# A change to a kernel

A Trainium2 kernel in Tile for eight cores. Each change is traced through the code before it is run; then its result is given, and at the end why.

## The inputs

From the reference program:

~~~python
D_MODEL = 2048
BATCH = 1
SEQ = 512
DEPTH = 1
CHUNK = 64
N_MIXERS = 2
EPS = 1e-6
SSM_EXPAND = 2
D_INNER = SSM_EXPAND * D_MODEL
SSM_HEADDIM = 64
SSM_HEADS = D_INNER // SSM_HEADDIM
SSM_GROUPS = 8
SSM_HEADS_PER_GROUP = SSM_HEADS // SSM_GROUPS
SSM_STATE = 128
SSM_CONV = 4
SSD_CHUNK = CHUNK
CONV_DIM = D_INNER + 2 * SSM_GROUPS * SSM_STATE
SSM_IN = D_INNER + CONV_DIM + SSM_HEADS
DT_MIN = 1e-3
DT_MAX = 1e-1
POOL_EXPAND = 2
D_POOL = POOL_EXPAND * D_MODEL
POOL_WINDOWS = (2, 4, 8, 16)
POOL_GROUPS = len(POOL_WINDOWS)
POOL_GROUP_DIM = D_POOL // POOL_GROUPS
kernel_name = "hybrid_ssd_multiscale_pool_trunk"
_drawn_inputs = setup_float32
def setup_float32(seed: int = 0) -> dict:
    key = jax.random.key(0)
    ks = jax.random.split(key, 20)
    n_a = (DEPTH + N_MIXERS - 1) // N_MIXERS
    n_b = DEPTH // N_MIXERS
    f32 = jnp.float32
    x = jax.random.normal(ks[0], (BATCH, SEQ, D_MODEL), f32)
    ln_g = 1.0 + 0.05 * jax.random.normal(ks[1], (DEPTH, D_MODEL), f32)
    final_g = 1.0 + 0.05 * jax.random.normal(ks[2], (D_MODEL,), f32)
    ssm_w_in = jax.random.normal(ks[3], (n_a, D_MODEL, SSM_IN), f32) * D_MODEL ** -0.5
    ssm_conv_w = jax.random.normal(ks[4], (n_a, SSM_CONV, CONV_DIM), f32) * SSM_CONV ** -0.5
    ssm_conv_b = 0.01 * jax.random.normal(ks[5], (n_a, CONV_DIM), f32)
    u_dt = jax.random.uniform(ks[6], (n_a, SSM_HEADS), f32)
    dt0 = jnp.exp(u_dt * (np.log(DT_MAX) - np.log(DT_MIN)) + np.log(DT_MIN))
    ssm_dt_bias = dt0 + jnp.log(-jnp.expm1(-dt0))
    ssm_a_log = jnp.log(jax.random.uniform(ks[7], (n_a, SSM_HEADS), f32, 1.0, 16.0))
    ssm_d = 1.0 + 0.1 * jax.random.normal(ks[8], (n_a, SSM_HEADS), f32)
    ssm_norm_g = 1.0 + 0.05 * jax.random.normal(ks[9], (n_a, D_INNER), f32)
    ssm_w_out = jax.random.normal(ks[10], (n_a, D_INNER, D_MODEL), f32) * D_INNER ** -0.5
    pool_w_in = jax.random.normal(ks[11], (n_b, D_MODEL, 2 * D_POOL), f32) * D_MODEL ** -0.5
    pool_w_group = jax.random.normal(ks[12], (n_b, POOL_GROUPS, POOL_GROUP_DIM, POOL_GROUP_DIM), f32) * POOL_GROUP_DIM ** -0.5
    pool_scale = 1.0 + 0.1 * jax.random.normal(ks[13], (n_b, D_POOL), f32)
    pool_w_out = jax.random.normal(ks[14], (n_b, D_POOL, D_MODEL), f32) * D_POOL ** -0.5
    return {"x": x, "ln_g": ln_g, "final_g": final_g,
            "ssm_w_in": ssm_w_in, "ssm_conv_w": ssm_conv_w, "ssm_conv_b": ssm_conv_b,
            "ssm_dt_bias": ssm_dt_bias, "ssm_a_log": ssm_a_log, "ssm_d": ssm_d,
            "ssm_norm_g": ssm_norm_g, "ssm_w_out": ssm_w_out,
            "pool_w_in": pool_w_in, "pool_w_group": pool_w_group,
            "pool_scale": pool_scale, "pool_w_out": pool_w_out}
def setup_float32(seed=0):
    import zlib
    import numpy as np
    out = dict(_drawn_inputs(seed))
    spreads = {}
    factors = {'ssm_conv_b': 5.767}
    for name, (base, spread) in spreads.items():
        noise = np.random.default_rng([zlib.crc32(name.encode()), seed]).standard_normal(out[name].shape)
        drawn = base * np.exp(spread * noise) if base else spread * noise
        out[name] = __import__('jax').numpy.asarray(drawn.astype(out[name].dtype))
    for name, factor in factors.items():
        out[name] = (out[name] * factor).astype(out[name].dtype)
    return out
def setup_inputs():
    return {k: jnp.asarray(v).astype(jnp.bfloat16) for k, v in setup_float32(0).items()}
~~~

## The kernel

This version passes the check below.

~~~python
from concourse import bass, mybir
BF = mybir.dt.bfloat16
F32 = mybir.dt.float32
ALU = mybir.AluOpType
ACTF = mybir.ActivationFunctionType
AX = mybir.AxisListType
EPS = 1e-6
D = 2048
T = 512
DI = 4096
KT = 16
W8 = ("core_a", "core_b", "hbm")
def input_shard_spec():
    return {
        "ssm_dt_bias": (None, W8),
        "ssm_a_log": (None, W8),
        "ssm_d": (None, W8),
        "ssm_norm_g": (None, W8),
        "ssm_w_out": (None, W8, None),
    }
def kernel(tc, ins, outs):
    nc = tc.nc
    out = outs[0]
    x = ins["x"]
    w_in = ins["ssm_w_in"]
    conv_w = ins["ssm_conv_w"]
    conv_b = ins["ssm_conv_b"]
    V, S, G, PE, SY = nc.vector, nc.scalar, nc.gpsimd, nc.tensor, nc.sync
    gpid = nc.gpsimd.partition_id()
    with tc.tile_pool(name="cst", bufs=1) as cst, \
         tc.tile_pool(name="wk", bufs=2) as wk, \
         tc.tile_pool(name="dram", bufs=1, space=bass.MemoryType.DRAM) as dram, \
         tc.tile_pool(name="ps", bufs=4, space=bass.MemoryType.PSUM) as ps:
        with tc.manual_schedule(engines={mybir.EngineType.PE, mybir.EngineType.Pool, mybir.EngineType.DVE, mybir.EngineType.Activation, mybir.EngineType.SP}):
            def sb(name, shape, dt=BF, tag=None):
                return cst.tile(shape, dt, name=name, tag=tag or name)
            def pA(name):
                return ps.tile([128, 512], F32, name=name, tag="A")
            def pB(name, shape=(128, 512), dt=F32):
                return ps.tile(list(shape), dt, name=name, tag="B")
            prow1 = sb("prow1", [16, 128])
            prow = sb("prow", [34, 128])
            hb = sb("hb", [128, 3, 8])
            xt = sb("xt", [128, 4, D], tag="t1")
            xv = x[0].rearrange("(a p) d -> p a d", p=128)
            wv = w_in[0].rearrange("(k p) n -> p k n", p=128)
            w_bc = sb("w_bc", [128, KT, 256])
            w_x = sb("w_x", [128, KT, 512], tag="t2")
            w_z = sb("w_z", [128, KT, 512])
            w_dt = sb("w_dt", [128, KT, 8])
            w_o = sb("w_o", [128, 4, D])
            S.dma_start(out=xt[:, :, 0:256], in_=xv[:, :, 0:256])
            SY.dma_start(out=prow1[:], in_=ins["ln_g"][0].rearrange("(k f) -> k f", f=128))
            pid = nc.sync.partition_id()
            def load_x(kg):
                SY.dma_start(out=xt[:, :, 512 * kg:512 * kg + 512], in_=xv[:, :, 512 * kg:512 * kg + 512])
            def load_wx(k0, k1):
                SY.dma_start(out=w_x[:, k0:k1, :], in_=wv[:, k0:k1, bass.ds(pid * 512 + 4096, 512)])
            load_wx(0, 2)
            SY.dma_start(out=xt[:, :, 256:512], in_=xv[:, :, 256:512])
            load_wx(2, 4)
            for kg in range(1, 4):
                load_x(kg)
                load_wx(4 * kg, 4 * kg + 4)
            for i, n in enumerate(("ssm_a_log", "ssm_dt_bias", "ssm_d")):
                SY.dma_start(out=hb[:, i, :], in_=ins[n][0:1, :].partition_broadcast(128))
            SY.dma_start(out=prow[30:34, :], in_=ins["ssm_norm_g"][0].rearrange("(k f) -> k f", f=128))
            SY.dma_start(out=w_dt[:], in_=wv[:, :, bass.ds(pid * 8 + 10240, 8)])
            for i in range(2):
                for kg in range(2):
                    ks = slice(8 * kg, 8 * kg + 8)
                    SY.dma_start(out=w_bc[:, ks, 128 * i:128 * i + 128],
                                 in_=wv[:, ks, bass.ds(pid * 128 + 8192 + 1024 * i, 128)])
            for kg in range(4):
                ks = slice(4 * kg, 4 * kg + 4)
                SY.dma_start(out=w_z[:, ks, :], in_=wv[:, ks, bass.ds(pid * 512, 512)])
            wov = ins["ssm_w_out"][0].rearrange("(k p) n -> p k n", p=128)
            for k in range(4):
                SY.dma_start(out=w_o[:, k, :], in_=wov[:, k, :])
            fg = sb("fg", [128, 256])
            xres = sb("xres", [128, 4, 256])
            for b in range(8):
                ps16, bs = slice(16 * b, 16 * b + 16), slice(256 * b, 256 * b + 256)
                SY.dma_start(out=fg[ps16, :], in_=ins["final_g"][bs].unsqueeze(0).partition_broadcast(16))
                SY.dma_start(out=xres[ps16, :, :],
                             in_=x[0].rearrange("(c q) d -> q c d", q=128)[bass.ds(pid * 16, 16), :, bs])
            ones = sb("ones", [128, 128])
            ident = sb("ident", [128, 128])
            U = sb("U", [128, 128])
            warm = sb("warm", [128, 512])
            V.memset(warm[:], 0.0)
            S.preload_act_table_set("natural_log_exp_and_others")
            G.memset(ones[:], 1.0)
            G.affine_select(out=ident[:], in_=ones[:], pattern=[[-1, 128]], compare_op=ALU.is_equal,
                            fill=0.0, base=0, channel_multiplier=1)
            for t in range(4):
                G.dma_start(out=prow[4 * t:4 * t + 4, :],
                            in_=conv_w[0, t, bass.ds(gpid * 512, 512)].rearrange("(k f) -> k f", f=128))
            G.dma_start(out=prow[16:20, :], in_=conv_w[0, :, bass.ds(gpid * 128 + 4096, 128)])
            G.dma_start(out=prow[20:24, :], in_=conv_w[0, :, bass.ds(gpid * 128 + 5120, 128)])
            G.dma_start(out=prow[24:28, :], in_=conv_b[0, bass.ds(gpid * 512, 512)].rearrange("(k f) -> k f", f=128))
            G.dma_start(out=prow[28:29, :], in_=conv_b[0:1, bass.ds(gpid * 128 + 4096, 128)])
            G.dma_start(out=prow[29:30, :], in_=conv_b[0:1, bass.ds(gpid * 128 + 5120, 128)])
            G.affine_select(out=U[:], in_=ones[:], pattern=[[1, 128]], compare_op=ALU.is_ge,
                            fill=0.0, base=0, channel_multiplier=-1)
            Ls = sb("Ls", [128, 128])
            G.affine_select(out=Ls[:], in_=ones[:], pattern=[[-1, 128]], compare_op=ALU.is_gt,
                            fill=0.0, base=0, channel_multiplier=1)
            epsc = sb("epsc", [128, 1], F32)
            G.memset(epsc[:], EPS)
            sel = sb("sel", [128, 2, 16])
            selz = sb("selz", [128, 3, 16])
            s16 = sb("s16", [128, 16], F32)
            comb = sb("comb", [128, 8, 16], F32)
            def consts():
                V.tensor_reduce(out=s16[:], in_=ident[:].rearrange("q (r p) -> q p r", p=16), axis=AX.X, op=ALU.add)
                V.memset(selz[:], 0.0)
                V.tensor_copy(sel[:, 0, :], s16[:])
                V.tensor_copy(sel[:, 1, :], s16[:])
                V.tensor_copy(selz[:, 1, :], s16[:])
                V.tensor_scalar(comb[:, 0, :], s16[:], 1.0 / D, None, ALU.mult)
                V.tensor_copy(comb[:, 1:8, :], comb[:, 0:1, :].to_broadcast([128, 7, 16]))
            wps = pB("wps")
            for _ in range(5):
                PE.matmul(wps[:], warm[:, 0:128], warm[:], start=True, stop=True)
            p1 = pB("p1", (128, 16), BF)
            PE.transpose(p1[:], prow1[:], ident[0:16, 0:16])
            lng = sb("lng", [128, 16], F32)
            V.tensor_copy(lng[:], p1[:])
            for _ in range(1):
                PE.matmul(wps[:], warm[:, 0:128], warm[:], start=True, stop=True)
            def taps(i):
                if i < 4:
                    return [cwh[:, 4 * t + i:4 * t + i + 1] for t in range(4)], cwh[:, 24 + i:25 + i]
                o = 16 + 4 * (i - 4)
                return [cwh[:, o + t:o + t + 1] for t in range(4)], cwh[:, 28 + i - 4:29 + i - 4]
            hT = sb("hT", [128, KT, T])
            accs = [pA("accx") for _ in range(4)]
            ssq = sb("ssq", [128, 4, 4], F32)
            xsq = sb("xsq", [128, 512], BF)
            xsq2 = sb("xsq2", [128, 512], BF)
            def stats(kg):
                for a in range(4):
                    xa = xt[:, a, 512 * kg:512 * kg + 512]
                    if a % 2 == 0:
                        S.activation(xsq[:], xa, ACTF.Square, accum_out=ssq[:, a, kg:kg + 1])
                    else:
                        V.scalar_tensor_tensor(xsq2[:], xa, 1.0, xa, ALU.mult, ALU.mult,
                                               accum_out=ssq[:, a, kg:kg + 1])
            pc = sb("pc", [128, 34], F32)
            cwh = sb("cwh", [128, 30], F32)
            rhl = sb("rhl", [128, 2, 4])
            rb_ps = pB("rb_ps")
            def rstd_bcast():
                for a in range(4):
                    for i in range(2):
                        PE.matmul(rb_ps[:, 128 * a:128 * a + 128], rhl[:, i, a:a + 1].to_broadcast([128, 128]), ident[:],
                                  start=(i == 0), stop=(i == 1))
            rstd = sb("rstd", [128, 4], F32)
            rstd_b = sb("rstd_b", [128, T], F32)
            rstd_h = sb("rstd_h", [128, T], F32)
            def xT(k):
                tp = pB("tp", (128, 512), BF)
                for a in range(4):
                    PE.transpose(tp[:, 128 * a:128 * a + 128], xt[:, a, 128 * k:128 * k + 128], ident[:])
                if k % 2 == 1:
                    S.activation(hT[:, k, :], tp[:], ACTF.Copy, scale=lng[:, k:k + 1])
                else:
                    V.tensor_scalar(hT[:, k, :], tp[:], lng[:, k:k + 1], None, ALU.mult)
            def xmm(k, i):
                PE.matmul(accs[i][:], w_x[:, k, 128 * i:128 * i + 128], hT[:, k, :], start=(k == 0), stop=(k == KT - 1))
            def token_rstd():
                V.tensor_reduce(out=rstd[:], in_=ssq[:], axis=AX.X, op=ALU.add)
                S.activation(rstd[:], rstd[:], ACTF.Ln, scale=1.0 / D, bias=epsc[:])
                S.activation(rstd[:], rstd[:], ACTF.Exp, scale=-0.5)
                V.tensor_copy(rhl[:, 0, :], rstd[:])
                V.tensor_tensor(rhl[:, 1, :], rstd[:], rhl[:, 0, :], ALU.subtract)
            hbf = sb("hbf", [128, 3, 8], F32)
            aneg = sb("aneg", [128, 8], F32)
            Dc = sb("Dc", [128, 4], F32)
            def params():
                pp = pB("pp", (128, 34), BF)
                PE.transpose(pp[:], prow[:], ident[0:34, 0:34])
                V.tensor_copy(pc[:], pp[:])
                V.tensor_scalar(cwh[:], pc[:, 0:30], 0.5, None, ALU.mult)
                V.tensor_copy(hbf[:], hb[:])
                S.activation(aneg[:], hbf[:, 0, :], ACTF.Exp)
                V.tensor_scalar(aneg[:], aneg[:], -1.0, None, ALU.mult)
                for h in range(2):
                    V.tensor_copy(Dc[64 * h:64 * h + 64, :], hbf[64 * h:64 * h + 64, 2, h::2])
            lead = {0: [0, 1], 1: [2, 3], 3: [4], 4: [5], 5: [6], 6: [7, 8], 7: [9], 8: [10, 11], 9: [12], 10: [13, 14], 11: [15]}
            for k in range(12):
                for t in lead.get(k, []):
                    xT(t)
                for i in range(4):
                    xmm(k, i)
                if k in (3, 5, 7, 9):
                    stats((k - 3) // 2)
                if k == 4:
                    consts()
                if k == 8:
                    params()
                if k == 10:
                    token_rstd()
            rstd_bcast()
            V.tensor_copy(rstd_b[:], rb_ps[:])
            for k in range(12, 16):
                xmm(k, 0)
            xs = [sb(f"xs{i}", [128, T]) for i in range(6)]
            xsD = sb("xsD", [128, 4, T])
            class Conv:
                def __init__(self, i):
                    self.i = i
                    self.w, self.b = taps(i)
                def xr(self, acc):
                    self.x = wk.tile([128, T + 4], BF, name="xr")
                    V.memset(self.x[:, 0:3], 0.0)
                    V.tensor_tensor(self.x[:, 3:3 + T], acc[:], rstd_b[:], ALU.mult)
                    self.t0 = wk.tile([128, T], F32, name="t0")
                    S.activation(self.t0[:], self.x[:, 0:T], ACTF.Identity, bias=self.b, scale=self.w[0])
                def s(self, t):
                    V.scalar_tensor_tensor(self.t0[:], self.x[:, t:t + T], self.w[t], self.t0[:], ALU.mult, ALU.add)
                def th(self):
                    self.h = wk.tile([128, T], F32, name="th")
                    S.activation(self.h[:], self.t0[:], ACTF.Tanh)
                def fin(self):
                    V.scalar_tensor_tensor(xs[self.i][:], self.h[:], 1.0, self.t0[:], ALU.add, ALU.mult)
                def skip(self):
                    S.activation(xsD[:, self.i, :], xs[self.i][:], ACTF.Copy, scale=Dc[:, self.i:self.i + 1])
            cx = [Conv(i) for i in range(4)]
            cB, cC = Conv(4), Conv(5)
            Bm, Cm = xs[4], xs[5]
            cx[0].xr(accs[0])
            dps = pB("dps", (128, 4, 8))
            for c in range(4):
                for k in range(KT):
                    PE.matmul(dps[:, c, :], hT[:, k, 128 * c:128 * c + 128], w_dt[:, k, :],
                              start=(k == 0), stop=(k == KT - 1))
            d1 = sb("d1", [128, 4, 8], F32)
            d2 = sb("d2", [128, 4, 8], F32)
            dtv = sb("dtv", [128, 4, 8], F32)
            abf = sb("abf", [128, 4, 8])
            cx[0].s(1)
            V.tensor_tensor(d1[:], dps[:], rstd[:].unsqueeze(2).to_broadcast([128, 4, 8]), ALU.mult)
            V.tensor_tensor(d1[:], d1[:], hbf[:, 1, :].unsqueeze(1).to_broadcast([128, 4, 8]), ALU.add)
            V.scalar_tensor_tensor(d2[:], d1[:], -1.0, d1[:], ALU.mult, ALU.min)
            S.activation(d2[:], d2[:], ACTF.Exp)
            S.activation(d2[:], d2[:], ACTF.Ln, bias=1.0)
            cx[0].s(2)
            V.scalar_tensor_tensor(dtv[:], d1[:], 0.0, d2[:], ALU.max, ALU.add)
            for k in range(12, 16):
                xmm(k, 1)
            cx[0].s(3)
            V.tensor_tensor(abf[:], dtv[:], aneg[:].unsqueeze(1).to_broadcast([128, 4, 8]), ALU.mult)
            cx[0].th()
            cx[1].xr(accs[1])
            for k in range(12, 16):
                xmm(k, 2)
            cx[2].xr(accs[2])
            cx[0].fin()
            for k in range(12, 16):
                xmm(k, 3)
            ewl = sb("ewl", [128, 2, 4, 8], F32)
            wts = sb("wts", [128, 6, 8], F32)
            cbm = sb("cbm", [128, 4, 128])
            Bt = sb("Bt", [128, 4, 128])
            Wl = [sb(f"Wl{c}", [128, 8, 128]) for c in range(2)]
            def decay_pre1():
                for c in range(2):
                    G.tensor_tensor(Wl[c][:], Ls[:].unsqueeze(1).to_broadcast([128, 8, 128]),
                                    abf[:, c, :].unsqueeze(2).to_broadcast([128, 8, 128]), ALU.mult)
            ecr = sb("ecr", [24, 128])
            ecd = dram.tile([24, 128], BF, name="ecd")
            ec = sb("ec", [128, 24 * 128])
            cst32 = sb("cst32", [24, 128], F32)
            cs3 = sb("cs3", [128, 16], F32)
            csd = dram.tile([16, 128], F32, name="csd")
            csb = sb("csb", [128, 16 * 128], F32)
            def decay_cs():
                cps = pB("cps", (128, 3, 32))
                ab32 = abf[:].rearrange("p c r -> p (c r)")
                PE.matmul(cps[:, 0, :], Ls[:], ab32, start=True, stop=True)
                PE.matmul(cps[:, 1, :], ones[:], ab32, start=True, stop=True)
                PE.matmul(cps[:, 2, :], U[:], ab32, start=True, stop=True)
                cst = pB("cst", (24, 128))
                PE.matmul(cst[:], abf[:, 1:4, :].rearrange("p c r -> p (c r)"), U[:], start=True, stop=True)
                S.activation(ewl[:].rearrange("p a c r -> p a (c r)"), cps[:, 0:2, :], ACTF.Exp)
                S.activation(ecr[:], cst[:], ACTF.Exp)
                S.copy(cst32[:], cst[:])
                S.copy(cs3[:], cps[:, 2, 16:32])
                SY.dma_start(out=ecd[:, :], in_=ecr[:])
                SY.dma_start(out=csd[:, :], in_=cst32[8:24, :])
                SY.dma_start(out=ec[:], in_=ecd[:, :].rearrange("r l -> (r l)").unsqueeze(0).partition_broadcast(128))
                SY.dma_start(out=csb[:], in_=csd[:, :].rearrange("r l -> (r l)").unsqueeze(0).partition_broadcast(128))
            def decayS(c, eng):
                for r in range(8 * c - 16, 8 * c - 8):
                    eng.tensor_scalar(csb[:, 128 * r:128 * r + 128], csb[:, 128 * r:128 * r + 128], cs3[:, r:r + 1], 0.0,
                                      ALU.subtract, ALU.min)
            def decayE(c):
                decs[c] = M[c]
                S.activation(decs[c][:].rearrange("p r l -> p (r l)"), csb[:, 1024 * (c - 2):1024 * (c - 1)], ACTF.Exp)
            def state_weights():
                V.tensor_copy(wts[:, 0, :], ewl[:, 0, 0, :])
                V.tensor_copy(wts[:, 2, :], ewl[:, 0, 1, :])
                V.tensor_copy(wts[:, 5, :], ewl[:, 0, 2, :])
                V.tensor_tensor(wts[:, 1, :], ewl[:, 0, 0, :], ewl[:, 1, 1, :], ALU.mult)
                V.tensor_tensor(wts[:, 3:5, :], wts[:, 1:3, :], ewl[:, 1, 2:3, :].to_broadcast([128, 2, 8]), ALU.mult)
            def decay_pre2():
                cbp = pB("cbp", (128, 4, 128))
                for c in range(4):
                    sl = slice(128 * c, 128 * c + 128)
                    PE.matmul(cbp[:, c, :], Bm[:, sl], Cm[:, sl], start=True, stop=True)
                btp = pB("btp", (128, 4, 128), BF)
                for c in range(4):
                    PE.transpose(btp[:, c, :], Bm[:, 128 * c:128 * c + 128], ident[:])
                S.copy(Bt[:], btp[:])
                V.tensor_tensor(cbm[:], cbp[:], U[:].unsqueeze(1).to_broadcast([128, 4, 128]), ALU.mult)
            M = [sb(f"M{c}", [128, 8, 128]) for c in range(4)]
            Ce = [None] + [sb(f"Ce{c}", [128, 8, 128]) for c in range(1, 4)]
            decs = {}
            def decayA(c, h):
                if h == 0:
                    decs[c] = sb(f"dec{c}", [128, 8, 128])
                hs = slice(4 * h, 4 * h + 4)
                sg = pB("sg", (128, 4, 128))
                for q in range(4):
                    PE.matmul(sg[:, q, :], Wl[c][:, 4 * h + q, :], U[:], start=True, stop=True)
                S.activation(decs[c][:, hs, :], sg[:], ACTF.Exp)
            def decayM(c, eng=G):
                eng.tensor_tensor(M[c][:], decs[c][:], cbm[:, c, :].unsqueeze(1).to_broadcast([128, 8, 128]), ALU.mult)
            def decayB(c, eng=V):
                eng.tensor_tensor(Ce[c][:], ec[:, 1024 * (c - 1):1024 * c].rearrange("p (r l) -> p r l", r=8),
                                Cm[:, 128 * c:128 * c + 128].unsqueeze(1).to_broadcast([128, 8, 128]), ALU.mult)
            xdt = sb("xdt", [128, 4, 4, 128])
            xdw = sb("xdw", [128, 6, 4, 128])
            def xpose(i):
                xp = pB("xp", (128, 4, 2, 64), BF)
                for c in range(4):
                    PE.transpose(xp[:, c].rearrange("p h d -> p (h d)"), xs[i][:, 128 * c:128 * c + 128], ident[:])
                V.tensor_tensor(xdt[:, :, i, :].rearrange("p c (h d) -> p c h d", h=2), xp[:],
                                dtv[:, :, 2 * i:2 * i + 2].unsqueeze(3).to_broadcast([128, 4, 2, 64]), ALU.mult)
                for v, n in ((0, 1), (1, 2), (3, 3)):
                    G.tensor_tensor(xdw[:, v:v + n, i, :].rearrange("p c (h d) -> p c h d", h=2),
                                    xdt[:, 0:n, i, :].rearrange("p c (h d) -> p c h d", h=2),
                                    wts[:, v:v + n, 2 * i:2 * i + 2].unsqueeze(3).to_broadcast([128, n, 2, 64]), ALU.mult)
            def proj(w, i, name, alloc, mid={}):
                acc = alloc(name)
                for k in range(KT):
                    if k in mid:
                        mid[k]()
                    PE.matmul(acc[:], w[:, k, 128 * i:128 * i + 128], hT[:, k, :], start=(k == 0), stop=(k == KT - 1))
                return acc
            def zproj(c, mid={}):
                acc = pA("accz")
                sl = slice(128 * c, 128 * c + 128)
                for i in range(4):
                    for k in range(KT):
                        if (i, k) in mid:
                            mid[i, k]()
                        PE.matmul(acc[:, 128 * i:128 * i + 128], w_z[:, k, 128 * i:128 * i + 128], hT[:, k, sl],
                                  start=(k == 0), stop=(k == KT - 1))
                return acc
            us = [sb(f"us{c}", [128, 4, 128]) for c in range(4)]
            sq = [sb(f"sq{c}", [128, 4, 128]) for c in range(4)]
            sz = sb("sz", [128, 4, 4, 128])
            zt = {}
            def gate_zA(c, acc):
                zr = wk.tile([128, 4, 128], BF, name="zr")
                V.tensor_tensor(zr[:], acc[:].rearrange("p (i l) -> p i l", i=4),
                                rstd_h[:, 128 * c:128 * c + 128].unsqueeze(1).to_broadcast([128, 4, 128]), ALU.mult)
                zt[c] = zr
                if c < 3:
                    gate_zT(c)
            def gate_zT(c):
                th = wk.tile([128, 4, 128], BF, name="zth")
                S.activation(th[:], zt[c][:], ACTF.Tanh)
                zt[c] = zt[c], th
            def gate_zB(c):
                zr, th = zt[c]
                V.scalar_tensor_tensor(sz[:, c], th[:], 1.0, zr[:], ALU.add, ALU.mult)
            Sb = [None] + [sb(f"Sb{c}", [128, 8, 64]) for c in range(1, 4)]
            def states():
                v = 0
                for c in range(1, 4):
                    up = pB("up")
                    for e in range(c):
                        PE.matmul(up[:], Bt[:, e, :], xdw[:, v].rearrange("p a b -> p (a b)"), start=(e == 0), stop=(e == c - 1))
                        v += 1
                    S.copy(Sb[c][:].rearrange("p r d -> p (r d)"), up[:])
            def ychunk(c):
                yp = pA("yp")
                for i in range(4):
                    for h in range(2):
                        r = 2 * i + h
                        o = yp[64 * h:64 * h + 64, 128 * i:128 * i + 128]
                        PE.matmul(o, xdt[:, c, i, 64 * h:64 * h + 64], M[c][:, r, :], start=True, stop=(c == 0))
                        if c > 0:
                            PE.matmul(o, Sb[c][:, r, :], Ce[c][:, r, :], start=False, stop=True)
                yD = wk.tile([128, 4, 128], BF, name="yD")
                sl = slice(128 * c, 128 * c + 128)
                V.tensor_tensor(yD[:], yp[:].rearrange("p (i l) -> p i l", i=4), xsD[:, :, sl], ALU.add)
                yDs[c] = yD
            yDs = {}
            def gate_y(c):
                V.tensor_tensor(us[c][:], yDs[c][:], sz[:, c], ALU.mult)
                S.activation(sq[c][:], us[c][:], ACTF.Square)
            def pair(a, b, t):
                a.s(t)
                b.s(t)
            wb = [w_bc[:, :, 128 * i:128 * i + 128] for i in range(2)]
            decay_pre1()
            G.tensor_scalar(w_o[:, 0, :], w_o[:, 0, :], pc[:, 30:31], None, ALU.mult)
            pair(cx[1], cx[2], 1)
            aB = proj(wb[0], 0, "accbc", pA, {8: decay_cs})
            cx[0].skip()
            cx[1].s(2)
            state_weights()
            cx[2].s(2)
            decayA(0, 0)
            cx[1].s(3)
            cx[1].th()
            cx[2].s(3)
            cx[2].th()
            cx[1].fin()
            cB.xr(aB)
            cx[2].fin()
            cx[3].xr(accs[3])
            def m1():
                decayA(0, 1)
            def m2():
                decayA(1, 0)
                cx[1].skip()
                pair(cB, cx[3], 1)
            aC = proj(wb[1], 0, "accbc", pA, {4: m1, 10: m2})
            xpose(0)
            pair(cB, cx[3], 2)
            def m3():
                decayA(1, 1)
                S.mul(rstd_h[:], rstd_b[:], 0.5)
            def m4():
                xpose(1)
                cB.s(3)
                cB.th()
                cx[3].s(3)
                cx[3].th()
                cC.xr(aC)
            def m5():
                cB.fin()
                cx[3].fin()
                cx[2].skip()
                cC.s(1)
            z0 = zproj(0, {(0, 12): m3, (1, 12): m4, (3, 0): m5})
            xpose(2)
            decayS(2, G)
            cC.s(2)
            cC.s(3)
            cC.th()
            gate_zA(0, z0)
            cC.fin()
            def m6():
                cx[3].skip()
            def m7():
                xpose(3)
                gate_zB(0)
            def m8():
                decay_pre2()
                decayE(2)
                decayM(0, V)
                decayM(1)
                decayB(2, G)
                decayM(2)
            z1 = zproj(1, {(1, 0): m6, (2, 4): m7})
            gate_zA(1, z1)
            def m9():
                V.tensor_scalar(w_o[:, 3, :], w_o[:, 3, :], pc[:, 33:34], None, ALU.mult)
            def m10():
                V.tensor_scalar(w_o[:, 2, :], w_o[:, 2, :], pc[:, 32:33], None, ALU.mult)
                for h in range(2):
                    hs = slice(1024 * h, 1024 * h + 1024)
                    S.activation(w_o[:, 1, hs], w_o[:, 1, hs], ACTF.Copy, scale=pc[:, 31:32])
            z2 = zproj(2, {(1, 0): m8, (1, 12): m9, (2, 12): m10})
            ychunk(0)
            gate_y(0)
            decayB(1)
            states()
            gate_zA(2, z2)
            gate_zB(1)
            gate_zB(2)
            decayB(3)
            S.preload_act_table_set("natural_log_exp_and_others")
            WD = D + 2
            recv = sb("recv", [128, 4, WD], tag="t2")
            every = sb("every", [128, 4, D], tag="t1")
            ssg = sb("ssg", [128, 4, 8], F32)
            fins = [sb(f"fin{c}", [128, 256]) for c in range(4)]
            with tc.collective(replica_groups=[list(range(8))],
                               shared_outs=[recv[:], every[:], ssg[:]], sems=16) as cc:
                selv = sel[:].rearrange("q a b -> q (a b)")
                selh = [selz[:, 1:3, :].rearrange("q a b -> q (a b)"), selz[:, 0:2, :].rearrange("q a b -> q (a b)")]
                pts = {}
                fs = {}
                incs = {}
                def send(c, lo, hi, last):
                    inc = cc.remote_dma_broadcast_einops(recv[:, c, lo:hi], pts[c][:, lo:hi], remote_sem=cc.sems[8 if c == 3 and last else c],
                                                         rearrange="R (S p) f -> S (R p) f")
                    if c == 3 and last:
                        cc.wait_inc(cc.sems[8], inc, acquire=[recv[:, c, lo:hi]])
                        return
                    incs[c] = incs.get(c, 0) + inc
                    if last:
                        cc.wait_inc(cc.sems[c], incs[c], acquire=[recv[:, c, 0:D] if c == 3 else recv[:, c, :]])
                def outproj(c, n, hook=None, hook2=None):
                    if n == 0:
                        pts[c] = wk.tile([128, WD], BF, name="pt")
                    pt = pts[c]
                    if n == (1 if c == 3 else 2):
                        sp = pB("sp", (128, 1))
                        for k in range(4):
                            PE.matmul(sp[:], sq[c][:, k, :], ones[:, 0:1], start=(k == 0), stop=(k == 3))
                        V.tensor_copy(pt[:, D:D + 1], sp[:])
                        V.tensor_tensor(pt[:, D + 1:D + 2], sp[:], pt[:, D:D + 1], ALU.subtract)
                    if c == 3 and n == 3:
                        for h in range(2):
                            op = pA("op")
                            cs_ = slice(1536 + 256 * h, 1792 + 256 * h)
                            for k in range(4):
                                PE.matmul(op[:, 0:256], us[c][:, k, :], w_o[:, k, cs_], start=(k == 0), stop=(k == 3))
                            if h == 0:
                                hook()
                            (S.copy if h == 0 else V.tensor_copy)(pt[:, cs_], op[:, 0:256])
                        hook2()
                    else:
                        op = pA("op")
                        for k in range(4):
                            PE.matmul(op[:], us[c][:, k, :], w_o[:, k, 512 * n:512 * n + 512], start=(k == 0), stop=(k == 3))
                            if k == 1 and hook:
                                hook()
                        (S.copy if n % 2 == 0 else V.tensor_copy)(pt[:, 512 * n:512 * n + 512], op[:])
                    if n == 1:
                        send(c, 0, 1024, False)
                        if c == 3:
                            inc = cc.remote_dma_broadcast_einops(recv[:, c, D:D + 2], pt[:, D:D + 2], remote_sem=cc.sems[4],
                                                                 rearrange="R (S p) f -> S (R p) f")
                            cc.wait_inc(cc.sems[4], inc, acquire=[recv[:, c, D:D + 2]])
                    if c == 3 and n == 2:
                        send(c, 1024, 1536, False)
                        cc.wait_inc(cc.sems[c], incs[c], acquire=[recv[:, c, 0:1536]])
                    if n == 3:
                        send(c, 1536 if c == 3 else 1024, D if c == 3 else WD, True)
                def row_scale(c):
                    s_ = pB("s_", (128, 4))
                    for j in range(4):
                        for i in range(2):
                            PE.matmul(s_[32 * j:32 * j + 32, 0:1], selv, recv[:, c, D + i:D + i + 1],
                                      start=(i == 0), stop=(i == 1))
                    sr = wk.tile([128, 1], F32, name="sr")
                    S.activation(sr[:], s_[:, 0:1], ACTF.Ln, scale=1.0 / DI, bias=epsc[:])
                    S.activation(sr[:], sr[:], ACTF.Exp, scale=-0.5)
                    return sr
                def gathered(c, ts, js=range(4)):
                    for t in ts:
                        for h in range(2):
                            for j in js:
                                lo = 512 * j + 256 * h
                                PE.matmul(t[32 * j:32 * j + 32, :], selh[h], recv[:, c, lo:lo + 256], start=(h == 0), stop=(h == 1))
                ob = sb("ob", [128, 2, D], tag="hT")
                late_t = {}
                def late(c, sr, f, ps=slice(0, 128)):
                    if c not in late_t:
                        late_t[c] = wk.tile([128, 1], F32, name="ssum"), wk.tile([128, 256], F32, name="rr")
                    ssum, rr = late_t[c]
                    def p0():
                        V.scalar_tensor_tensor(rr[ps, :], f[ps, :], sr[ps, :], xres[ps, c, :], ALU.mult, ALU.add)
                    def p1():
                        S.activation(xsq[ps, 0:256], rr[ps, :], ACTF.Square, accum_out=ssum[ps, :])
                        V.tensor_tensor(fins[c][ps, :], rr[ps, :], fg[ps, :], ALU.mult)
                    def rows(j0, j1, m):
                        ev = every[:, c, 512 * j0:512 * j1]
                        inc = cc.remote_dma_broadcast_einops(ev, fins[c][32 * j0:32 * j1, :], remote_sem=cc.sems[m],
                                                             repeat="R (b p) f -> S (R p) (b f)", sizes={"b": 2 * (j1 - j0)})
                        cc.wait_inc(cc.sems[m], inc, acquire=[ev])
                    def sums():
                        inc = cc.remote_dma_broadcast_einops(ssg[:, c, :], ssum[:], remote_sem=cc.sems[9 + c],
                                                             repeat="R (b p) f -> S (R p) (b f)", sizes={"b": 8})
                        cc.wait_inc(cc.sems[9 + c], inc, acquire=[ssg[:, c, :]])
                    return p0, p1, rows, sums
                def early(c, sr, f):
                    ssum = wk.tile([128, 1], F32, name="ssum")
                    rr = wk.tile([128, 256], F32, name="rr")
                    rg = wk.tile([128, 256], BF, name="rg")
                    V.scalar_tensor_tensor(rr[:], f[:], sr[:], xres[:, c, :], ALU.mult, ALU.add)
                    S.activation(xsq[:, 0:256], rr[:], ACTF.Square, accum_out=ssum[:])
                    V.tensor_tensor(rg[:], rr[:], fg[:], ALU.mult)
                    return ssum, rg
                def early_out(c, ssum, rg):
                    s2 = pB("s2", (128, 1))
                    PE.matmul(s2[:], comb[:].rearrange("q a b -> q (a b)"), ssum[:], start=True, stop=True)
                    rs = wk.tile([128, 1], F32, name="rs")
                    S.activation(rs[:], s2[:], ACTF.Ln, bias=epsc[:])
                    S.activation(rs[:], rs[:], ACTF.Exp, scale=-0.5)
                    V.tensor_scalar(fins[c][:], rg[:], rs[:], None, ALU.mult)
                    inc = cc.remote_dma_broadcast_einops(every[:, c, :], fins[c][:], remote_sem=cc.sems[5 + c],
                                                         repeat="R (b p) f -> S (R p) (b f)", sizes={"b": 8})
                    cc.wait_inc(cc.sems[5 + c], inc, acquire=[every[:, c, :]])
                    for j in range(4):
                        js = slice(512 * j, 512 * j + 512)
                        SY.dma_start(out=out[0, 128 * c:128 * c + 128, js], in_=every[:, c, js])
                def row_norm(c):
                    rs = wk.tile([128, 1], F32, name="rs")
                    V.tensor_reduce(out=rs[:], in_=ssg[:, c, :], axis=AX.X, op=ALU.add)
                    S.activation(rs[:], rs[:], ACTF.Ln, scale=1.0 / D, bias=epsc[:])
                    S.activation(rs[:], rs[:], ACTF.Exp, scale=-0.5)
                    return rs
                def scale_rows(c, rs, j):
                    js = slice(512 * j, 512 * j + 512)
                    V.tensor_scalar(ob[:, c % 2, js], every[:, c, js], rs[:], None, ALU.mult)
                def store(c, j0, j1):
                    js = slice(512 * j0, 512 * j1)
                    SY.dma_start(out=out[0, 128 * c:128 * c + 128, js], in_=ob[:, c % 2, js])
                def y(c):
                    ychunk(c)
                    gate_y(c)
                def comb_hook(c):
                    sr = row_scale(c)
                    f = pB("f", (128, 256))
                    gathered(c, (f,))
                    held = early(c, sr, f)
                    return lambda: early_out(c, *held)
                outproj(0, 0)
                outproj(0, 1, lambda: y(1))
                outproj(0, 2)
                outproj(0, 3)
                outproj(1, 0)
                decayS(3, V)
                decayE(3)
                outproj(1, 1, lambda: y(2))
                outproj(1, 2)
                outproj(1, 3)
                held = {}
                def first(c):
                    held[c] = comb_hook(c)
                z3 = zproj(3, {(0, 4): lambda: first(0), (1, 12): lambda: (held[0](), decayM(3, V)), (2, 6): lambda: first(1)})
                gate_zA(3, z3)
                outproj(2, 0, lambda: held[1]())
                gate_zT(3)
                S.preload_act_table_set("natural_log_exp_and_others")
                outproj(2, 1)
                ychunk(3)
                outproj(2, 2)
                gate_zB(3)
                gate_y(3)
                outproj(2, 3)
                outproj(3, 0)
                outproj(3, 1)
                outproj(3, 2)
                sr2 = row_scale(2)
                f2 = pB("f", (128, 256))
                gathered(2, (f2,))
                parts2 = late(2, sr2, f2)
                outproj(3, 3, lambda: parts2[0](), lambda: parts2[1]())
                parts2[3]()
                parts2[2](0, 2, 7)
                parts2[2](2, 4, 15)
                sr3 = row_scale(3)
                f3 = pB("f", (128, 256))
                gathered(3, (f3,), range(3))
                parts3 = late(3, sr3, f3, slice(0, 96))
                f4 = pB("f", (128, 256))
                gathered(3, (f4,), (3,))
                parts4 = late(3, sr3, f4, slice(96, 128))
                parts3[0]()
                parts3[1]()
                parts3[2](0, 2, 13)
                rs2 = row_norm(2)
                parts4[0]()
                scale_rows(2, rs2, 0)
                store(2, 0, 1)
                parts4[1]()
                parts4[3]()
                parts4[2](2, 4, 14)
                scale_rows(2, rs2, 1)
                store(2, 1, 2)
                scale_rows(2, rs2, 2)
                store(2, 2, 3)
                rs3 = row_norm(3)
                scale_rows(2, rs2, 3)
                store(2, 3, 4)
                for j in range(2):
                    scale_rows(3, rs3, j)
                    store(3, j, j + 1)
                scale_rows(3, rs3, 2)
                scale_rows(3, rs3, 3)
                store(3, 2, 4)
~~~

## The check

Each version is built for the chip and then run in the instruction-level simulator with its race detector on. The run must end, and the outputs must be finite and agree with the reference within bounds. A version can fail by a data race, a semaphore race, a deadlock, NaN or inf, wrong values, a read of memory that it has not written, or a refusal by the build. The simulator fills memory that was never written with NaN and refuses most reads of bytes that still belong to an earlier tile. Tile gives a tile its slot at its first write; tiles of one tag take their slots in the order in which the code first writes them, while other ready work may be reordered; a deadlock over slots is found when the kernel is built.

## Change 1, to the kernel above

~~~diff
--- before.py
+++ after.py
@@ -79,11 +79,12 @@
                 SY.dma_start(out=w_o[:, k, :], in_=wov[:, k, :])
             fg = sb("fg", [128, 256])
             xres = sb("xres", [128, 4, 256])
-            for b in range(8):
-                ps16, bs = slice(16 * b, 16 * b + 16), slice(256 * b, 256 * b + 256)
-                SY.dma_start(out=fg[ps16, :], in_=ins["final_g"][bs].unsqueeze(0).partition_broadcast(16))
-                SY.dma_start(out=xres[ps16, :, :],
-                             in_=x[0].rearrange("(c q) d -> q c d", q=128)[bass.ds(pid * 16, 16), :, bs])
+            def late_loads():
+                for b in range(8):
+                    ps16, bs = slice(16 * b, 16 * b + 16), slice(256 * b, 256 * b + 256)
+                    SY.dma_start(out=fg[ps16, :], in_=ins["final_g"][bs].unsqueeze(0).partition_broadcast(16))
+                    SY.dma_start(out=xres[ps16, :, :],
+                                 in_=x[0].rearrange("(c q) d -> q c d", q=128)[bass.ds(pid * 16, 16), :, bs])
             ones = sb("ones", [128, 128])
             ident = sb("ident", [128, 128])
             U = sb("U", [128, 128])
@@ -275,7 +276,7 @@
             cst32 = sb("cst32", [24, 128], F32)
             cs3 = sb("cs3", [128, 16], F32)
             csd = dram.tile([16, 128], F32, name="csd")
-            csb = sb("csb", [128, 16 * 128], F32)
+            csb = [None, None] + [sb(f"csb{c}", [128, 8 * 128], F32) for c in (2, 3)]
             def decay_cs():
                 cps = pB("cps", (128, 3, 32))
                 ab32 = abf[:].rearrange("p c r -> p (c r)")
@@ -287,18 +288,20 @@
                 S.activation(ewl[:].rearrange("p a c r -> p a (c r)"), cps[:, 0:2, :], ACTF.Exp)
                 S.activation(ecr[:], cst[:], ACTF.Exp)
                 S.copy(cst32[:], cst[:])
-                S.copy(cs3[:], cps[:, 2, 16:32])
+                S.mul(cs3[:], cps[:, 2, 16:32], -1.0)
                 SY.dma_start(out=ecd[:, :], in_=ecr[:])
                 SY.dma_start(out=csd[:, :], in_=cst32[8:24, :])
-                SY.dma_start(out=ec[:], in_=ecd[:, :].rearrange("r l -> (r l)").unsqueeze(0).partition_broadcast(128))
-                SY.dma_start(out=csb[:], in_=csd[:, :].rearrange("r l -> (r l)").unsqueeze(0).partition_broadcast(128))
-            def decayS(c, eng):
-                for r in range(8 * c - 16, 8 * c - 8):
-                    eng.tensor_scalar(csb[:, 128 * r:128 * r + 128], csb[:, 128 * r:128 * r + 128], cs3[:, r:r + 1], 0.0,
-                                      ALU.subtract, ALU.min)
-            def decayE(c):
+                for c in (2, 3):
+                    if c == 3:
+                        SY.dma_start(out=ec[:], in_=ecd[:, :].rearrange("r l -> (r l)").unsqueeze(0).partition_broadcast(128))
+                    SY.dma_start(out=csb[c][:], in_=csd[8 * c - 16:8 * c - 8, :].rearrange("r l -> (r l)")
+                                 .unsqueeze(0).partition_broadcast(128))
+                late_loads()
+            def decayE(c, h):
                 decs[c] = M[c]
-                S.activation(decs[c][:].rearrange("p r l -> p (r l)"), csb[:, 1024 * (c - 2):1024 * (c - 1)], ACTF.Exp)
+                for r in range(4 * h, 4 * h + 4):
+                    b = 8 * (c - 2) + r
+                    S.activation(M[c][:, r, :], csb[c][:, 128 * r:128 * r + 128], ACTF.Exp, bias=cs3[:, b:b + 1])
             def state_weights():
                 V.tensor_copy(wts[:, 0, :], ewl[:, 0, 0, :])
                 V.tensor_copy(wts[:, 2, :], ewl[:, 0, 1, :])
@@ -327,7 +330,11 @@
                     PE.matmul(sg[:, q, :], Wl[c][:, 4 * h + q, :], U[:], start=True, stop=True)
                 S.activation(decs[c][:, hs, :], sg[:], ACTF.Exp)
             def decayM(c, eng=G):
-                eng.tensor_tensor(M[c][:], decs[c][:], cbm[:, c, :].unsqueeze(1).to_broadcast([128, 8, 128]), ALU.mult)
+                cb = cbm[:, c, :].unsqueeze(1).to_broadcast([128, 8, 128])
+                if c < 2:
+                    eng.tensor_tensor(M[c][:], decs[c][:], cb, ALU.mult)
+                else:
+                    eng.scalar_tensor_tensor(M[c][:], M[c][:], 1.0, cb, ALU.min, ALU.mult)
             def decayB(c, eng=V):
                 eng.tensor_tensor(Ce[c][:], ec[:, 1024 * (c - 1):1024 * c].rearrange("p (r l) -> p r l", r=8),
                                 Cm[:, 128 * c:128 * c + 128].unsqueeze(1).to_broadcast([128, 8, 128]), ALU.mult)
@@ -445,13 +452,13 @@
                 cx[3].th()
                 cC.xr(aC)
             def m5():
+                decayE(2, 0)
                 cB.fin()
                 cx[3].fin()
                 cx[2].skip()
                 cC.s(1)
             z0 = zproj(0, {(0, 12): m3, (1, 12): m4, (3, 0): m5})
             xpose(2)
-            decayS(2, G)
             cC.s(2)
             cC.s(3)
             cC.th()
@@ -459,12 +466,12 @@
             cC.fin()
             def m6():
                 cx[3].skip()
+                decayE(2, 1)
             def m7():
                 xpose(3)
                 gate_zB(0)
             def m8():
                 decay_pre2()
-                decayE(2)
                 decayM(0, V)
                 decayM(1)
                 decayB(2, G)
@@ -487,7 +494,6 @@
             gate_zB(1)
             gate_zB(2)
             decayB(3)
-            S.preload_act_table_set("natural_log_exp_and_others")
             WD = D + 2
             recv = sb("recv", [128, 4, WD], tag="t2")
             every = sb("every", [128, 4, D], tag="t1")
@@ -630,9 +636,10 @@
                 outproj(0, 1, lambda: y(1))
                 outproj(0, 2)
                 outproj(0, 3)
+                S.preload_act_table_set("natural_log_exp_and_others")
+                decayE(3, 0)
                 outproj(1, 0)
-                decayS(3, V)
-                decayE(3)
+                decayE(3, 1)
                 outproj(1, 1, lambda: y(2))
                 outproj(1, 2)
                 outproj(1, 3)
~~~

### Trace

1. The diff, hunk by hunk.
 - The `fg`/`xres` loads move into `late_loads()`: same sixteen DMAs on SP, same indices.
 - `csb` becomes a list, two tiles of `[128, 1024]` F32, own tags `csb2`, `csb3`.
 - `decay_cs`: `cs3` is now negated by `S.mul`; the SP DMAs are reordered as csb2, ec, csb3, then `late_loads()`.
 - `decayS` is gone; `decayE(c, h)` does four `Exp` activations with `bias=cs3[:, b:b+1]` into `M[c]`.
 - `decayM` for c of 2 or 3 becomes `scalar_tensor_tensor` with min 1.0, then mult by `cbm`.
 - Call sites: `m5` gets `decayE(2, 0)`, `m6` gets `decayE(2, 1)`; `decayS(2, G)` and the old call in `m8` go.
 - The table preload moves from before the collective to after `outproj(0, 3)`, followed by `decayE(3, 0)`; `decayE(3, 1)` comes after `outproj(1, 0)`.

2. Late loads: are `fg` and `xres` written before their first read? `late_loads()` runs inside `decay_cs`, the hook at k=8 of `proj(wb[0], ...)`. The first readers are in `early`: `xres[:, c, :]` and `fg[:]`, reached from `first(0)` within `zproj(3, ...)`, far later in the code. Trips b=0, b=4 and b=7 write partitions 0:16, 64:80 and 112:128, so all 128 are covered. The names are bound before the function is called, and `pid` is still the SP value. Tile places the waits from DMA to reader. Closed.

3. Could SP block for ever? The SP sequence is ecd, csd, csb2, ec, csb3, then the loads. ecd needs `ecr` and csd needs `cst32`, both written by ACT from `cst`, whose matmul is ahead in PE order. None of these needs anything produced by the late loads. All weight loads (`w_bc`, `w_z`, `w_o`) are already issued earlier. No cycle appears.

4. DRAM round trip. `csd[:, :]` receives `cst32[8:24, :]`, 16 rows. For c=2 the read is `csd[0:8]`, for c=3 `csd[8:16]`; each flattens to 1024 floats, broadcast to 128 partitions, matching `csb[c][:]`. The rows of `cst` come from `abf[:, 1:4]`, so rows 8:16 are chunk 2 and rows 16:24 are chunk 3. Those become csd rows 0:8 and 8:16. The Trainium skill warns that two DMAs on one queue are not ordered, so a completion wait is needed; Tile's read-after-write tracking on the `csd` tile supplies it. Space: 8192 bytes per partition before, two times 4096 after, so no growth.

5. Bias columns. `cps[:, 2, 16:32]` is chunks 2 and 3, 16 columns, and `cs3` holds its negative. For c=2, h=0, r runs 0..3 and b=0..3. For c=2, h=1, r=7 gives b=7. For c=3, r=0 gives b=8 and r=7 gives b=15. `csb[c][:, 128*r:...]` is the matching head. An activation computes func(scale*in + bias), so the argument is cs[l] - cs[s], as the old `ALU.subtract` gave. `cs3` is F32 `[128,1]` in SBUF, legal as a bias. ACT reads `cs3` after writing it on the same engine; Tile inserts that dependency.

6. Order of the M writes. `decayE(2,0)` is in `m5` (zproj 0), `decayE(2,1)` in `m6` (zproj 1), `decayM(2)` in `m8` (zproj 2), and `ychunk(2)` comes in `outproj(1, 1)`. For c=3: `decayE(3,0)`, `decayE(3,1)`, then `decayM(3, V)` in z3 at (1,12), then `ychunk(3)`. `decayM(0, V)` and `decayM(1)` still use `decs[0]` and `decs[1]` from `decayA`. No unwritten bytes are read, and nothing calls `decayS` any more.

7. Is `G.scalar_tensor_tensor` legal? Its operands `M[2]` and `cbm` are bf16 SBUF, and 1.0 is an immediate, so no PSUM is touched. The Trainium skill does not say that Pool lacks this instruction, nor that it has it. On V for c=3 both tensors start at partition 0, one quadrant. In-place output has the same pattern as the input. No refusal is shown, though the Pool form stays a small uncertainty.

8. Table preload. Between the old place and the new one ACT runs Copy and Square, plus Tanh for c=1 and 2 before. The Trainium skill states that a load is placed before each activation that needs one, so the moved hint affects timing only. The interleaved Exp in `m5`/`m6` is covered by the same rule.

9. What range does `Exp` now see? Formerly `ALU.min` with 0.0 came before it. Now nothing bounds cs[l] - cs[s]. M has s on partitions and l on the free axis. For l < s the cumulative sums are of negative numbers, so cs[l] - cs[s] is positive, up to the full decay of 127 steps. These entries lie under the mask `U`, which is applied only later in `cbm`.

10. Size of that argument. `ssm_a_log` is log of uniform 1..16, so |A| is up to 16. `ssm_dt_bias` inverts softplus at dt0 log-uniform from 1e-3 to 0.1. The raw dt projection has standard deviation near 1 (normalised rows times D^-0.5 weights), which raises the mean of softplus to roughly 1.5 to 1.65 times dt0. With dt0 = 0.1 and A = 16 the 127-step sum is about 0.155*16*127 = 315. The fp32 exponential overflows above 88.7, which needs dt0*|A| near 0.45. For |A| = 12 that is dt0 > 0.037, about a fifth of the log range. Over all |A|, around one head in ten qualifies, so several of 64 heads spread over eight cores. Some core almost surely writes +inf into `M[2]` in the lower corner.

11. Does the inf reach the output? `decayM` takes min(inf, 1.0) = 1, times `cbm` = 0 at masked places, giving 0. Kept entries l >= s have argument at most about 0, with exp at most 1, so the min leaves them. No inf*0 product is formed, since min precedes mult. The final values would therefore be right on arithmetic alone. The infinite values exist only in `M[2]`/`M[3]` between two instructions.

12. Weighing. Addresses, order, slots, semaphores and space close. The single fault is the lost clamp before `Exp`: the activation writes inf on the way, and that is certain from the inputs. Inf on the way counts as a failure where each instruction's values are checked for finiteness; the later min repairs the output only. If only outputs were checked, the version would pass. The forecast leans towards non-finite values met at `decayE(2, ...)`, with a pass as the close alternative.

Verdict before the run: it produces NaN or inf (chance of passing: 43 in 100).

### Result

The version was refused by the build.

~~~text
ValueError: I-914: Engine Pool is invalid for TensorScalarPtr instruction. Must be DVE. A scalar_tensor_tensor runs only on the Vector engine (DVE), and the compiler refuses the program. Use nc.vector.scalar_tensor_tensor
~~~

## Trying a fix

The message says that a scalar_tensor_tensor runs only on the Vector engine and that one was issued on Pool. In the changed `decayM(c, eng=G)`, the branch for c of 2 or 3 calls `eng.scalar_tensor_tensor`. Hook `m8` calls `decayM(2)` without an engine, so `eng` is `G`; before the change that call was a `tensor_tensor`, which Pool accepts. Step 7 left this legality open. `decayM(3, V)` names the Vector engine, `decayM(1)` stays on the `tensor_tensor` branch, and every other printed scalar_tensor_tensor is on `V`. The repair has to issue chunk 2's fused min and multiply on Vector. Naming `V` at this call keeps the clamp before the mask and leaves `decayM(1)` on Pool; a changed default would move that call too.

~~~diff
--- before.py
+++ after.py
@@ -476,5 +476,5 @@
                 decayM(1)
                 decayB(2, G)
-                decayM(2)
+                decayM(2, V)
             z1 = zproj(1, {(1, 0): m6, (2, 4): m7})
             gate_zA(1, z1)
~~~

No scalar_tensor_tensor is left on Pool. `V` reaches `decayM(2, V)` after `cbm`, and both `decayE(2, ...)` calls precede it, so no wait cycle or new tile arises. The first fault may have hidden one more: `Exp` without a prior clamp can write infinity into `M[2]` and `M[3]`. The min with 1.0 comes before the multiply by zero, and the check as printed asks for finite outputs, so a pass is likely. Chance of passing: 84 in 100.

The patched version produced NaN or inf.

~~~text
concourse.bass_interp.WorkerFailure: Worker process crashed during simulation: 1 (exit code 1), 2 (exit code 1), 4 (exit code 1), 5 (exit code 1), 6 (exit code 1), 7 (exit code 1), 8 (exit code 1)
Worker 1 raised bass_rust.NonfiniteError: dt.float32@csb2_527_set:[[1024, 128], [1, 128]]_acted has 203 nonfinite elements, 1.239013671875%
(The other workers' errors are in this exception's `raised`, and on stderr.)
~~~

### A second try, on top of the first

The run shows the first fault is gone: the build accepts the program, and a fault it hid now shows, the one step 9 found. Worker 1 raised a NonfiniteError with 203 nonfinite elements; 1.239013671875% is 203 of 16384, one 128 by 128 head, and the name holds `csb2`. The `Exp` in `decayE` forms `csb[c] + cs3` with no bound. For l below s that sum is positive and passes 88.7 in fast-decaying heads. Removing `decayS` with its `ALU.min` set this off; the later min of 1.0 acts after the check of the activation. The repair has to bound the sum before `Exp`. The negated `cs3` is added and clamped at 0.0 just before it, on Pool for chunk 2 and Vector for chunk 3, as formerly; both chunks share this line.

~~~diff
--- before.py
+++ after.py
@@ -302,5 +302,7 @@
                 for r in range(4 * h, 4 * h + 4):
                     b = 8 * (c - 2) + r
-                    S.activation(M[c][:, r, :], csb[c][:, 128 * r:128 * r + 128], ACTF.Exp, bias=cs3[:, b:b + 1])
+                    cr = csb[c][:, 128 * r:128 * r + 128]
+                    (G if c == 2 else V).tensor_scalar(cr, cr, cs3[:, b:b + 1], 0.0, ALU.add, ALU.min)
+                    S.activation(M[c][:, r, :], cr, ACTF.Exp)
             def state_weights():
                 V.tensor_copy(wts[:, 0, :], ewl[:, 0, 0, :])
~~~

Each argument of `Exp` is now at most 0, so each result lies between 0 and 1, and the later min changes nothing. The four calls of `decayE` clamp all sixteen heads once. No tile is added. Pool and Vector wait only for `cs3` and the `csb` loads, issued earlier, and `S` waits for them, so no cycle appears. The remaining risk is another fault in the moved loads or order, which the failed run did not reach. Chance of passing: 93 in 100.

The patched version passed the check.

The passing run confirms the pair: `decayM(2, V)` for the build and the clamp before `Exp` for the finiteness check; it was not run on a chip. Both faults are cured for the check. By the arithmetic of step 11 the min before the mask already kept the outputs right, so the clamp answers the simulator's rule on an activation's result and mends no wrong output. The pair gives up folding the subtraction into the activation's bias and moves chunk 2's mask off Pool. With the clamp back, the min with 1.0 is redundant, so a plain `tensor_tensor` on Pool is another repair of the build fault, not run. The first try took a pass as likely from "asks for finite outputs", but the simulator also stops at an activation's nonfinite result.

## Why change 1 failed

Two rules decide. The build's message gives the first: `scalar_tensor_tensor` is an instruction of the Vector engine alone. The kernel before the change kept it, since `decayM` then used `tensor_tensor`. The run after the first try gives the other: the simulator refuses a nonfinite result of an activation, even where a later instruction would remove it. Before the change the clamp at 0.0 in `decayS` protected `Exp`.

On a chip. The build refuses this version, so no program exists and nothing reaches a chip.

The trace in hindsight. Step 7 reached the right place, `G.scalar_tensor_tensor`, but closed with "No refusal is shown" and kept only "a small uncertainty". It relied on the operands being in SBUF. The printed code gave a sign: each `scalar_tensor_tensor` in the passing kernel is written on `V`, while `G` issues memset, affine_select, tensor_tensor, tensor_scalar and DMAs.

Steps 9 to 12 forecast the infinity at `decayE(2, ...)`, and the run after the first try showed it. The build had merely stopped first. Step 11 is right that the min precedes the multiply, and step 12 is right that this does not help where each instruction's values are checked. Step 12 is false where it calls the lost clamp "The single fault": the Pool instruction was a fault of its own, and the one reported first. Its sentence that the version would pass if only outputs were checked is false too, since the build refuses it. The verdict therefore named the second fault, because step 12 dropped the doubt that step 7 had left about the build.

To carry over. When a change replaces an instruction inside a helper with an engine parameter, list every call with the engine it resolves to, defaults included, and check that this engine accepts the new instruction; `scalar_tensor_tensor` belongs on the Vector engine only. When a clamp moves behind an `Exp`, check the result of the `Exp` itself, since the simulator refuses an infinity that a later min would remove.
